# A change to a kernel

A Trainium2 kernel in Tile. Each change is traced through the code before it is run; then its result is given, and at the end why.

## The inputs

From the reference program:

~~~python
D_MODEL = 1024
BATCH = 1
SEQ = 256
DEPTH = 2
N_MIXERS = 2
D_FF = 2816
HG_HEADS = 8
HG_KEY = D_MODEL // HG_HEADS
HG_VAL = D_MODEL // HG_HEADS
HG_CHUNK = 64
FOX_HEADS = 16
FOX_HEAD_DIM = D_MODEL // FOX_HEADS
Q_BLOCK = 128
N_HG_LAYERS = (DEPTH + 1) // 2
N_FOX_LAYERS = DEPTH // 2
EPS = 1e-6
MASK_VALUE = -1e30
MIN_GATE = 1e-30
DEPTH_2 = 1
CHUNK = 64
SB_HEADS = 8
SB_HEAD_DIM = 64
SB_WIDTH = SB_HEADS * SB_HEAD_DIM
DA_HEADS = 4
DA_HEAD_DIM = 64
DA_V_DIM = 2 * DA_HEAD_DIM
DA_QK_WIDTH = DA_HEADS * 2 * DA_HEAD_DIM
DA_V_WIDTH = DA_HEADS * DA_V_DIM
N_SUB = 3
NEG = -1e30
IN_SIZES = (SB_WIDTH, SB_WIDTH, SB_WIDTH, DA_QK_WIDTH, DA_QK_WIDTH, DA_V_WIDTH, D_MODEL, D_MODEL)
IN_WIDTH = sum(IN_SIZES)
IN_SPLITS = tuple(int(v) for v in np.cumsum(IN_SIZES)[:-1])
_drawn_inputs = setup_inputs
def setup_inputs(seed=0):
    out = dict(first_inputs(seed))
    for name, value in second_inputs(seed + 1).items():
        if name != "x":
            out[name + "_2"] = value
    return out
def setup_inputs(seed=0):
    import zlib
    import numpy as np
    out = dict(_drawn_inputs(seed))
    spreads = {}
    factors = {'fox_q_norm_g': 7.245,
     'fox_k_norm_g': 8.0,
     'b_ada_2': 4.715,
     'da_lambda_q1_2': 40.574,
     'da_lambda_k1_2': 64.0,
     'da_lambda_q2_2': 2.96,
     'da_subln_2': 12.908}
    for name, (base, spread) in spreads.items():
        noise = np.random.default_rng([zlib.crc32(name.encode()), seed]).standard_normal(out[name].shape)
        drawn = base * np.exp(spread * noise) if base else spread * noise
        out[name] = __import__('jax').numpy.asarray(drawn.astype(out[name].dtype))
    for name, factor in factors.items():
        out[name] = (out[name] * factor).astype(out[name].dtype)
    return out
~~~

## The kernel

This version passes the check below. Parts that the changes do not touch are left out, as marked.

~~~python
import contextlib
import math
import numpy as np
import concourse.bass as bass
from concourse import mybir
from concourse.masks import make_identity
F32 = mybir.dt.float32
F32R = mybir.dt.float32r
U32 = mybir.dt.uint32
AF = mybir.ActivationFunctionType
ALU = mybir.AluOpType
AX = mybir.AxisListType
PSUM = bass.MemoryType.PSUM
D = 1024
FF = 2816
P = 128
NT = 2
EPS = 1e-6
LN_MIN = math.log(1e-30)
NEG = -1e30
CK = 2
PACING = dict(hg=dict(most=3, pace=3.5, wait=0.0, a=1.6, d=1.1), fox=dict(most=5, pace=1.5, wait=0.1, a=1.4, d=1.4),
              tm=dict(most=4, pace=2.5, wait=0.3, a=0.7, d=1.3))
LEVELS = (64, 32, 16, 8, 4, 2, 1)
SLICES = ((0, 512), (512, 512), (1024, 256), (1280, 512), (1792, 512), (2304, 512))
C_U = 0
C_LM = C_U + 9 * 128
C_FOXM = C_LM + 7 * 64
C_SEL = C_FOXM + 256
C_DIST = C_SEL + 16
C_STR = C_DIST + 384
C_SUF = C_STR + 384
C_WIDE = C_SUF + 128
C_N = C_WIDE + 128
def constants():
# ... lines 36 to 38 left out
    c[:, C_U:C_U + P] = s > t
    for n, l in enumerate(LEVELS):
        mid = (t // (2 * l)) * 2 * l + l
        c[:, C_U + (n + 1) * P:C_U + (n + 2) * P] = np.where(t >= mid, (s >= mid) & (s <= t), (s > t) & (s < mid))
        sec = np.arange(64)
        sec = (sec // l) * 2 * l + l + sec % l
        lo = (sec // (2 * l)) * 2 * l
        c[:, C_LM + n * 64:C_LM + (n + 1) * 64] = (s >= lo[None, :]) & (s < lo[None, :] + l)
    c[:, C_U + 8 * P:C_U + 9 * P] = s <= t
    c[:, C_FOXM + P:C_FOXM + 2 * P] = np.where(t <= s, 0.0, NEG)
    for h in range(16):
        c[h, C_SEL + h] = -1.0
        c[32 + h, C_SEL + h] = -1.0
    for k, (q0, k0) in enumerate(((0, 0), (P, 0), (P, P))):
        qp, kp = s + q0, t + k0
        c[:, C_DIST + k * P:C_DIST + (k + 1) * P] = np.where(kp // 64 <= qp // 64, -np.abs(qp - kp), -1e34)
    for k, (k0, q0) in enumerate(((0, 0), (0, P), (P, P))):
        c[:, C_STR + k * P:C_STR + (k + 1) * P] = (s + k0) < (t + q0)
    c[:, C_SUF:C_SUF + P] = -(s > t).astype(np.float32)
    c[:, C_WIDE:C_WIDE + P] = (s == t) | (s // 32 < t // 32)
    return c
class Program:
    def __init__(self, tc, p, es):
        self.tc, self.nc, self.p = tc, tc.nc, p
        nc = self.nc
        def pool(name, bufs, space=None):
            kw = {} if space is None else {"space": space}
            return es.enter_context(tc.tile_pool(name=name, bufs=bufs, **kw))
        self.const = pool("const", 1)
        self.rawp = pool("raw", 5)
        self.hp = pool("hp", 6)
        self.lp = pool("lp", 6)
        self.up = pool("up", 1)
        self.mod = pool("mod", 5)
        self.w2 = pool("w2", 14)
        self.q2 = pool("q2", 15)
        self.o2 = pool("o2", 8)
        self.w1 = pool("w1", 6)
        self.q1 = pool("q1", 2)
        self.sm = pool("sm", 4)
        self.ad = pool("ad", 3)
        self.acc = pool("acc", 5, PSUM)
        self.tp = pool("tp", 3, PSUM)
        self.ident = self.const.tile([P, P], F32, name="ident")
        make_identity(nc, self.ident)
        self.mhalf = self.const.tile([P, 8], F32, name="mhalf")
        nc.vector.memset(self.mhalf, -0.5)
        self.X = [self.const.tile([P, D], F32, name=f"X{t}") for t in range(NT)]
        for h in range(2):
            nc.sync.dma_start(self.X[0][:, h * 512:(h + 1) * 512], p["x"][:P, h * 512:(h + 1) * 512])
        self.uh = [self.up.tile([P, 8, P], F32R, name=f"uh{t}") for t in range(NT)]
        self.ul = [self.up.tile([P, 8, P], F32R, name=f"ul{t}") for t in range(NT)]
        self.cT = self.const.tile([P, 256], F32R, name="cT")
        nc.gpsimd.memset(self.cT.bitcast(F32), 0.0)
        self.last_silu = None
        self.begin = True
        self.jobs = []
    def side(self):
        while self.jobs:
            if next(self.jobs[0], None) is not None:
                return
            self.jobs.pop(0)
    def t2(self, shape, dt=F32):
        return self.w2.tile([P] + list(shape), dt, name="w2", tag="w2")
    def tq(self, shape, dt=F32):
        return self.q2.tile([P] + list(shape), dt, name="q2", tag="q2")
    def to(self, shape, dt=F32):
        return self.o2.tile([P] + list(shape), dt, name="o2", tag="o2")
    def tq1(self, shape, dt=F32):
        return self.q1.tile([P] + list(shape), dt, name="q1", tag="q1")
    def t1(self, shape, dt=F32):
        return self.w1.tile([P] + list(shape), dt, name="w1", tag="w1")
    def tm(self, shape, dt=F32):
        return self.mod.tile([P] + list(shape), dt, name="mod", tag="mod")
    def ts(self, n, tag):
        return self.sm.tile([P, n], F32, name=tag, tag=tag)
    def tad(self, n, dt=F32):
        return self.ad.tile([P, n], dt, name="ad", tag="ad")
    def bank(self, shape=(512,)):
        return self.tp.tile([P] + list(shape), F32, name="T", tag="T")
    def abank(self, shape=(512,)):
        return self.acc.tile([P] + list(shape), F32, name="acc", tag="acc")
    def split(self, hi, lo, src):
        self.nc.scalar.copy(hi, src)
        self.nc.vector.tensor_sub(lo, src, hi.bitcast(F32))
    def loadw(self, views, shape, spare=False):
        nc = self.nc
        raw = self.rawp.tile([P] + list(shape), F32, name="raw", tag="raw")
        n = shape[-1] // len(views)
        for j, v in enumerate(views):
            nc.sync.dma_start(raw[:, :, j * n:(j + 1) * n], v)
        if shape[0] == 2:
            parts = [(slice(None), j, slice(None)) for j in range(2)]
        else:
            parts = [(slice(None), 0, slice(j * 512, (j + 1) * 512)) for j in range(2)]
        if spare:
            halves = [(self.t2([512], F32R), self.tq([512], F32R)) for _ in parts]
        else:
            H = self.hp.tile([P] + list(shape), F32R, name="H", tag="H")
            L = self.lp.tile([P] + list(shape), F32R, name="L", tag="L")
            halves = [(H[c], L[c]) for c in parts]
        for (h, l), c in zip(halves, parts):
            self.split(h, l, raw[c])
        return halves
    def load_in(self, views, n, spare=8):
        chunks = {}
        def get(k):
            k0 = k // CK * CK
            if k0 not in chunks:
                chunks[k0] = self.loadw([v[k0 * P:(k0 + CK) * P, :].rearrange("(k p) f -> p k f", p=P) for v in views],
                                        [CK, n * len(views)], k0 >= spare)
            return chunks[k0][k - k0]
        return get, n * len(views)
    def mm3(self, out, xh, xl, H, L, first, last):
        mm = self.nc.tensor.matmul
        mm(out, xh, H, start=first, stop=False)
        mm(out, xh, L, start=False, stop=False)
        mm(out, xl, H, start=False, stop=last)
    def project(self, t, W, evac, k0=0, k1=8, state=None):
        get, n = W
        state = {} if state is None else state
        if "A" not in state:
            state["A"] = self.abank()
        A = state["A"]
        for k in range(k0, k1):
            H, L = get(k)
            self.mm3(A[:, :n], self.uh[t][:, k, :], self.ul[t][:, k, :], H, L, k == 0, k == 7)
            work = evac(t, A) if k == 7 else None
            yield 3 * n / 2400.0
            if work:
                yield "load", work
    def transpose_split(self, src, hi, lo, nk):
        for k0 in range(0, nk, 4):
            n = min(4, nk - k0)
            T = self.bank([4, P])
            for j in range(n):
                self.nc.tensor.transpose(T[:, j, :], src[:, (k0 + j) * P:(k0 + j + 1) * P], self.ident)
            self.split(hi[:, k0:k0 + n, :], lo[:, k0:k0 + n, :], T[:, :n, :])
    def rstd(self, ss, n, width):
        r = self.ts(n, f"r{n}")
        self.nc.gpsimd.tensor_scalar(r, ss, 1.0 / width, EPS, op0=ALU.mult, op1=ALU.add)
        r2 = self.ts(n, f"rs{n}")
        self.last_pow = self.nc.gpsimd.tensor_tensor(r2, r, self.mhalf[:, :n], op=ALU.pow)
        return r2
    def brow(self, src, n=D, queue=None):
        b = self.tm([n])
        (queue or self.nc.gpsimd).dma_start(b, src.to_broadcast([P, n]))
        return b
    def norm(self, t, gain, shift=None):
# ... lines 188 to 190 left out
        halves = [slice(h * 512, (h + 1) * 512) for h in range(2)]
        for h, c in enumerate(halves):
            sq = xn[h] if shift is None else self.tq([512])
            nc.scalar.activation(sq, self.X[t][:, c], AF.Square, scale=D ** -0.5, accum_out=s2[:, h:h + 1])
            if shift is not None:
                nc.gpsimd.tensor_tensor(xn[h], self.X[t][:, c], gain[:, c], op=ALU.mult)
        r = self.rstd2(s2)
        for h, c in enumerate(halves):
            if shift is None:
                nc.vector.scalar_tensor_tensor(xn[h], self.X[t][:, c], r, gain[:, c], op0=ALU.mult, op1=ALU.mult)
            else:
                nc.vector.scalar_tensor_tensor(xn[h], xn[h], r, shift[:, c], op0=ALU.mult, op1=ALU.add)
        def transposes():
            for h in range(2):
                self.transpose_split(xn[h], self.uh[t][:, 4 * h:4 * h + 4, :], self.ul[t][:, 4 * h:4 * h + 4, :], 4)
        return transposes
    def rstd2(self, s2):
        r = self.ts(1, "r1")
        self.nc.gpsimd.tensor_scalar(r, s2[:, 0:1], s2[:, 1:2], EPS, op0=ALU.add, op1=ALU.add)
        r2 = self.ts(1, "rs1")
        self.last_pow = self.nc.gpsimd.tensor_tensor(r2, r, self.mhalf[:, :1], op=ALU.pow)
        return r2
    def residual(self, weight):
        def finish(t, Y):
            for h in range(2):
                x = self.X[t][:, h * 512:(h + 1) * 512]
                if weight == 1.0:
                    self.nc.vector.tensor_add(x, x, Y[h])
                else:
                    self.nc.vector.scalar_tensor_tensor(x, Y[h], weight, x, op0=ALU.mult, op1=ALU.add)
        return finish
    def post_norm(self, tiles):
        def finish(t, Y):
# ... lines 224 to 227 left out
            halves = [slice(h * 512, (h + 1) * 512) for h in range(2)]
            for h, c in enumerate(halves):
                nc.scalar.activation(self.tq([512]), Y[h], AF.Square, scale=D ** -0.5, accum_out=s2[:, h:h + 1])
                if h == 1:
                    r = self.rstd2(s2)
                nc.vector.tensor_tensor(z[h], Y[h], gt[:, c], op=ALU.mult)
            for h, c in enumerate(halves):
                nc.vector.scalar_tensor_tensor(self.X[t][:, c], z[h], r, self.X[t][:, c], op0=ALU.mult, op1=ALU.add)
        return finish
    def weave(self, stream, most, pace, wait, a, d):
# ... lines 238 to 240 left out
        def after(chain):
            t = now
            for op in chain.split():
                e, time = op[0], float(op[1:])
                t = max(t + wait, busy[e])
                busy[e] = t + time * stretch[e]
                t += time
            return t + wait * .5
        def met(keys):
            return all(k in done for k in keys)
        while True:
            while queue and len(active) < most and met(queue[0][3]):
                key, gen, at, needs, paced = queue.pop(0)
                at = max([at, free] + [done[k] for k in needs])
                free = at + pace * paced
                active.append([at, key, gen, None])
            for x in active:
                if x[3] is not None and met(x[3]):
                    x[0], x[3] = max([x[0]] + [done[k] for k in x[3]]), None
            ready = [a for a in active if a[3] is None and a[0] <= now]
            flows = not ended and (head is None or met(head) and all(done[k] <= now for k in head))
            if ready and (turn or not flows):
                task = ready[0]
                step = next(task[2], None)
                if step is None:
                    done[task[1]] = task[0]
                    active.remove(task)
# ... lines 268 to 271 left out
                else:
                    now += step[0]
                    ends = after(step[1])
                    task[0] = now + step[2] if len(step) > 2 else ends
                    turn = False
            elif flows:
                head = None
                item = next(stream, None)
                if item is None:
                    ended = True
                elif isinstance(item, float):
# ... lines 283 to 292 left out
            else:
                if ended and not active and not queue:
                    return
                waits = [a[0] for a in active if a[3] is None and a[0] > now]
                if head is not None:
                    waits += [done[k] for k in head if k in done and done[k] > now]
                assert waits, (head, [q[0] for q in queue], [a[1:] for a in active])
                now = min(waits)
    def first_pair(self, W1, W2, evac1, evac2, transposes):
        st = {}
        if self.begin:
            self.begin = False
            st = [{}, {}]
            for k0 in (0, 4):
                for t in range(NT):
                    if (k0, t) == (0, 1):
                        transposes()
                    yield from self.project(t, W1, evac1, k0, k0 + 4, st[t])
            for t in range(NT):
                yield from self.project(t, W2, evac2)
# ... lines 313 to 322 left out
    def spare(self):
        return 4 if self.long else 8
    def pair(self, W1, W2, evac1, evac2, after1, after2, transposes=None):
        if transposes is not None:
            yield from self.first_pair(W1, W2, evac1, evac2, transposes)
            yield from after1
        else:
            for t in range(NT):
                yield from self.project(t, W1, evac1)
            yield from after1
            for t in range(NT):
                yield from self.project(t, W2, evac2)
        yield from after2
    def out_stream(self, hT, w, nk, finish, last, need=None):
        W, Y = {}, {}
        def piece(t, k, halves=(0, 1)):
            if need is not None:
                yield "need", need(t, k)
            if k not in W:
                W[k] = self.loadw([w[k * P:(k + 1) * P, :].rearrange("(k p) f -> p k f", p=P)], [1, D], nk - last <= k < nk - 6)
            if t not in Y:
                Y[t] = [self.abank() for _ in range(2)]
            hi, lo = hT(t, k)
            for h in halves:
                self.mm3(Y[t][h], hi, lo, *W[k][h], k == 0, k == nk - 1)
            yield 3 * 512 * len(halves) / 2400.0
        def tail(k0, n):
            return [(q, (0, 1)) for q in range(k0, nk - n)] + [(q, (h,)) for h in range(2) for q in range(nk - n, nk)]
        k = 0
# ... lines 352 to 360 left out
        after = finish(0, Y[0])
# ... lines 362 to 371 left out
        def transposes(c0, n):
            for t in range(NT):
                hs = [self.t2([4, P], F32R), self.tq([4, P], F32R)]
                self.transpose_split(S.pop((t, c0)), hs[0], hs[1], n // P)
                for j in range(n // P):
                    where[t, c0 // P + j] = [x[:, j, :] for x in hs]
        def run(gen):
            for _ in gen:
                pass
            if c0:
                self.side()
        before = None
        for c0, n in SLICES:
            def gate(t, A):
                s = self.to([512])
                self.last_silu = nc.scalar.activation(s[:, :n], A[:, :n], AF.Silu)
                S[t, c0] = s
            def up(t, A):
                s = S[t, c0]
                nc.vector.tensor_tensor(s[:, :n], s[:, :n], A[:, :n], op=ALU.mult)
# ... lines 392 to 407 left out
    def lnexp(self):
        es = contextlib.ExitStack()
        with contextlib.ExitStack() as a:
            if self.last_silu is not None:
                a.enter_context(self.tc.issue_after(self.last_silu.ins))
            pre = self.nc.scalar.preload_act_table_set("natural_log_exp_and_others")
        es.enter_context(self.tc.issue_after(pre.ins))
        return es
    def log_sigmoid(self, x, n, soft, tile):
        nc = self.nc
        l = tile([n])
        mn = tile([n]) if soft else l
        nc.scalar.activation(l, x, AF.Abs)
        nc.scalar.activation(l, l, AF.Exp, scale=-1.0)
        nc.scalar.activation(l, l, AF.Ln, bias=1.0)
        nc.vector.scalar_tensor_tensor(mn, x, 0.0, l, op0=ALU.min, op1=ALU.subtract)
        if not soft:
            return mn
        return mn, l
    def hgrn2(self, w, gain, w_out, finish):
        nc, p = self.nc, self.p
        U = self.tm([9 * P], F32R)
        raw = self.tm([9 * P])
# ... lines 431 to 439 left out
        def group(g):
            Wqz = self.load_in([w[:, j * D + g * 256:j * D + (g + 1) * 256] for j in (0, 1)], 256)
            Wig = self.load_in([w[:, j * D + g * 256:j * D + (g + 1) * 256] for j in (2, 3)], 256)
            R = {}
# ... lines 444 to 456 left out
            def ig(t, B):
                vg = self.tq([512])
                v, gs = vg[:, :256], vg[:, 256:].rearrange("p (h c) -> p h c", h=2)
                nc.scalar.copy(v, B[:, :256])
                mn = self.log_sigmoid(B[:, 256:], 256, False, self.tq1)
                nc.scalar.activation(mn, mn, AF.Exp)
                nc.vector.tensor_tensor(gs.rearrange("p h c -> p (h c)"), mn, B[:, 256:], op=ALU.mult)
                nc.gpsimd.tensor_tensor(gs, gs, og[:, None, :].to_broadcast([P, 2, P]), op=ALU.mult)
                R["v", t], R["gs", t] = v, gs
                return "a.26 a.26 a.26 a.26 d.34 a.26 d.34 p.6"
# ... lines 467 to 470 left out
        def unit(g, t, R):
            T = self.bank([4, P])
# ... lines 473 to 478 left out
            EKA = R["eka"]
            x0 = 1 - t
            EK, EQ = [[], []], [[], []]
# ... lines 482 to 502 left out
            B = self.bank()
            W = B[:, :256].rearrange("p (h c) -> p h c", h=2)
            SC = [self.bank([3, 2, 64]), B[:, 256:].rearrange("p (n h c) -> p n h c", n=2, h=2)]
            if t == 1:
                X = self.abank([2, P])
                xs = self.t1([2, P])
            for h in range(2):
# ... lines 510 to 514 left out
                for n, l in enumerate(LEVELS[2:]):
                    q2 = EQ[h][x0 + 2 + n].rearrange("p (b h s) -> p b h s", h=2, s=l)[:, :, 1, :]
                    nc.tensor.matmul(SC[n // 3][:, n % 3, h, :].rearrange("p (b s) -> p b s", s=l), EK[h][x0 + 2 + n], q2, start=True, stop=True)
                if t == 1:
                    nc.tensor.matmul(X[:, h, :], EKA[:, h, :], EQ[h][7], start=True, stop=True)
            yield "done", ("scores", 2 * g + t)
            if t == 1:
                nc.scalar.copy(xs, X)
            S = self.t1([2, P])
            nc.vector.tensor_tensor(S, W, wide[:, None, :].to_broadcast([P, 2, P]), op=ALU.mult)
            for n, l in enumerate(LEVELS[2:]):
                nc.vector.copy_predicated(
                    S.rearrange("p g (b h s) -> p g b h s", h=2, s=l)[:, :, :, 1, :],
                    lm[:, 2 + n, :].rearrange("p (b s) -> p b s", s=l)[:, None, :, :].to_broadcast([P, 2, 64 // l, l]),
                    SC[n // 3][:, n % 3].rearrange("p g (b s) -> p g b s", s=l))
            yield 2.0, "a.26 d.34 d.25 d.25 d.25 d.25 d.25", 5.0
            yield "need", [("v", g)]
            O = self.bank([2, P])
            for h in range(2):
                nc.tensor.matmul(O[:, h, :], S[:, h, :], R["v", t][:, h * P:(h + 1) * P], start=True, stop=t == 0)
                if t == 1:
                    nc.tensor.matmul(O[:, h, :], xs[:, h, :], R["v", 0][:, h * P:(h + 1) * P], start=False, stop=True)
            o = self.t1([2, P])
            ss = self.ts(2, "s2")
# ... lines 539 to 546 left out
        def stream():
            for g in range(4):
                yield from group(g)
            yield from self.out_stream(lambda t, k: [x[:, k % 4, :] for x in oT[t][k // 4]], w_out, 8, finish, 6,
                                       need=lambda t, k: [(k // 2, t)])
        self.weave(self.plain(stream()), **PACING["hg"])
    @staticmethod
    def plain(stream):
        return (x for x in stream if not (isinstance(x, tuple) and x[0] == "group"))
    def fox(self, w, bf, qg, kg, w_out, finish):
        nc, p = self.nc, self.p
# ... lines 558 to 564 left out
        sel = self.sm.tile([P, 16], F32R, name="sel", tag="sel", bufs=1)
# ... lines 566 to 570 left out
        zw = [self.t2([8, 48], F32R) for _ in range(2)]
        self.split(*[x.rearrange("p k (j h) -> p k j h", j=3) for x in zw], zraw[:, :, None, :].to_broadcast([P, 8, 3, 16]))
        cT = self.cT
        oT = [[[self.to([4, P], F32R) for _ in range(2)] for _ in range(2)] for _ in range(NT)]
        def forget():
            Z = self.bank([256])[:48]
# ... lines 577 to 579 left out
            l, c = self.t1([256])[:48], self.t1([256])[:48]
            hi = self.t1([256], F32R)[:48]
            nc.scalar.activation(l, Z, AF.Abs, bias=bias[:48])
            nc.scalar.activation(l, l, AF.Exp, scale=-1.0)
            nc.scalar.activation(l, l, AF.Ln, bias=1.0)
            nc.vector.tensor_scalar(c, Z, bias[:48], 0.0, op0=ALU.add, op1=ALU.min)
            nc.vector.tensor_tensor_scan(c, c, l, 0.0, op0=ALU.add, op1=ALU.subtract)
            nc.scalar.copy(cT[:16], c[:16])
            nc.scalar.copy(hi[32:], c[32:])
            nc.vector.tensor_sub(cT[32:48], c[32:], hi[32:].bitcast(F32))
            yield 2.7, "a.26 a.26 a.26 d.5 a.26 d.34"
        def group(g):
            Wqk = self.load_in([w[:, j * D + g * 256:j * D + (g + 1) * 256] for j in (0, 1)], 256)
            Wvg = self.load_in([w[:, j * D + g * 256:j * D + (g + 1) * 256] for j in (2, 3)], 256)
            R = {"kT": self.tq([2, 256]), "sum": [self.ts(4, "sum4") for _ in range(NT)]}
            def qk(t, A):
                qn = self.tq([8, 64])
                nc.scalar.activation(qn.rearrange("p h c -> p (h c)"), A, AF.Square)
                ss = self.ts(8, "ss8")
                nc.vector.tensor_reduce(ss, qn, axis=AX.X, op=ALU.add)
                r = self.rstd(ss, 8, 64)
                nc.vector.tensor_tensor(qn, A.rearrange("p (h c) -> p h c", c=64), r[:, :, None].to_broadcast([P, 8, 64]), op=ALU.mult)
                R["qn", t] = qn
                return "a.48 d.6 d.07 p1.6 d.6"
            def vg(t, B):
                vg = self.tq([512])
                v, sg = vg[:, :256], vg[:, 256:]
                nc.scalar.copy(v, B[:, :256])
                mn = self.log_sigmoid(B[:, 256:], 256, False, self.tq1)
                nc.scalar.activation(sg, mn, AF.Exp)
                R["v", t], R["sg", t] = v, sg
                return "a.26 a.26 a.3 a.3 d.34 a.3"
# ... lines 612 to 617 left out
        def turn(R):
            for t in range(NT):
                T = self.bank([4, P])
                for j in range(4):
                    nc.tensor.transpose(T[:, j, :], R["qn", t].rearrange("p h c -> p (h c)")[:, j * P:(j + 1) * P], self.ident)
                qz = self.tq([2, 2, P])
                nc.gpsimd.memset(qz[64:, :, 0, :], 0.0)
# ... lines 625 to 631 left out
        def unit(g, h, R):
            kT, SUM = R["kT"], R["sum"]
            S = self.abank([384])
            lhs = sel[:, 4 * g + h:4 * g + h + 1].to_broadcast([P, P])
            Pm = self.t2([384])
            tiles = [(t, slice(0, 128) if t == 0 else slice(128, 384), (t + 1) * P) for t in range(NT)]
            for t, c, n in tiles:
                nc.tensor.matmul(S[:, c], R["qz", t][:, h // 2, h % 2, :], kT[:, h // 2, :n], start=True, stop=False)
                nc.tensor.matmul(S[:, c], lhs, cT[:, :n], start=False, stop=True)
            for t, c, n in tiles:
                nm = self.ts(1, "nm")
                nc.vector.tensor_tensor_reduce(Pm[:, c], S[:, c], mask[:, 256 - n:], scale=-1.0, scalar=3e38,
                                               op0=ALU.add, op1=ALU.min, accum_out=nm)
                nc.scalar.activation(Pm[:, c], Pm[:, c], AF.Exp, scale=-1.0, bias=nm, accum_out=SUM[t][:, h:h + 1])
            yield 0.8, "d.22 d.35 a.38 a.49"
            T = self.bank([3, P])
            for j in range(3):
                nc.tensor.transpose(T[:, j, :], Pm[:, j * P:(j + 1) * P], self.ident)
            PT = self.t2([3, P])
            nc.vector.tensor_copy(PT, T)
            yield 0.3, "d.47"
            yield "need", [("v", g)]
            if h == 0:
                R["o"] = self.bank([2, 4, 64])
            O = R["o"]
            vc = slice(64 * h, 64 * h + 64)
            nc.tensor.matmul(O[:, 0, h, :], PT[:, 0, :], R["v", 0][:, vc], start=True, stop=True)
            nc.tensor.matmul(O[:, 1, h, :], PT[:, 1, :], R["v", 0][:, vc], start=True, stop=False)
            nc.tensor.matmul(O[:, 1, h, :], PT[:, 2, :], R["v", 1][:, vc], start=False, stop=True)
            if h < 3:
                yield 0.6, ""
                return
            os = []
            for t in range(NT):
                r = self.ts(4, "rsum4")
                nc.vector.reciprocal(r, SUM[t])
                sg = R["sg", t].rearrange("p (h c) -> p h c", c=64)
                nc.gpsimd.tensor_tensor(sg, sg, r[:, :, None].to_broadcast([P, 4, 64]), op=ALU.mult)
                o = self.t1([256])
                nc.vector.tensor_tensor(o.rearrange("p (h c) -> p h c", c=64), O[:, t], sg, op=ALU.mult)
                os.append(o)
            yield 0.3, "d.1 p.6 d.34 p.6 d.34"
            for t in range(NT):
                self.transpose_split(os[t], *[x[:, 2 * (g % 2):2 * (g % 2) + 2, :] for x in oT[t][g // 2]], 2)
            yield 0.4, "a.26 d.34 a.26 d.34"
        def stream():
            for g in range(4):
                yield from group(g)
            yield from self.out_stream(lambda t, k: [x[:, k % 4, :] for x in oT[t][k // 4]], w_out, 8, finish, 6,
                                       need=lambda t, k: [(k // 2, 3)])
        self.weave(self.plain(stream()), **PACING["fox"])
    def ada_start(self):
        nc, p = self.nc, self.p
        cs = self.const.tile([P, 8], F32, name="cs")
        nc.gpsimd.dma_start(cs, p["c_2"].rearrange("o (k p) -> p (o k)", p=P))
        self.last_silu = nc.scalar.activation(cs, cs, AF.Silu)
        self.cs = cs
        ones = self.const.tile([P, P], F32R, name="onesr")
        nc.vector.memset(ones.bitcast(F32), 1.0)
        self.onesr = ones
    def ada(self, col, use, n=512):
        nc, p = self.nc, self.p
        a = self.tad(n)
        nc.gpsimd.memset(a, 0.0)
        nc.gpsimd.dma_start(a[0:1, :], p["b_ada_2"][:, col:col + n])
        for k0 in range(0, 8, CK):
            raw = self.rawp.tile([P, CK, n], F32, name="raw", tag="raw")
            nc.sync.dma_start(raw, p["w_ada_2"][0, k0 * P:(k0 + CK) * P, col:col + n].rearrange("(k p) f -> p k f", p=P))
            for k in range(CK):
                nc.vector.scalar_tensor_tensor(a, raw[:, k, :], self.cs[:, k0 + k:k0 + k + 1], a, op0=ALU.mult, op1=ALU.add)
            yield 1
        s = [self.tad(n, F32R) for _ in range(2)]
        self.split(s[0], s[1], a)
        yield 1
        T = self.bank()
        for j in range(2):
            nc.tensor.matmul(T[:, :n], self.onesr, s[j], start=j == 0, stop=j == 1)
        use(T[:, :n])
    def ada_jobs(self, i, weight):
        nc, p = self.nc, self.p
        tiles = {}
        def tile(key, row=None):
            if key not in tiles:
                tiles[key] = self.tm([D]) if row is None else self.brow(row)
            return tiles[key]
        def job(part, h):
            c = slice(h * 512, (h + 1) * 512)
            def use(T):
                if part == 0:
                    nc.scalar.copy(tile("shift")[:, c], T)
                else:
                    g = tile("gain" if part == 1 else "post", p["norm_pre_2" if part == 1 else "norm_post_2"][0, i:i + 1, :])[:, c]
                    nc.vector.scalar_tensor_tensor(g, T, 1.0 if part == 1 else weight, g,
                                                   op0=ALU.add if part == 1 else ALU.mult, op1=ALU.mult)
            return self.ada((3 * i + part) * D + h * 512, use)
        return tiles, [[job(part, h) for h in range(2)] for part in range(3)]
    def token_mixer(self, lambda_init, finish):
        nc, p = self.nc, self.p
        w = p["w_in_2"][0]
        cm = self.tm([384 + 384 + 128 + 128 + 128])
        nc.gpsimd.dma_start(cm[:, :896], p["consts"][:, C_DIST:C_DIST + 896])
        dist, strict, suf, none, sub = cm[:, :384], cm[:, 384:768], cm[:, 768:896], cm[:, 896:1024], cm[:, 1024:]
        nc.vector.memset(none, -1.0)
        nc.gpsimd.dma_start(sub, p["da_subln_2"].to_broadcast([P, P]))
        nc.vector.tensor_scalar(sub, sub, 1.0 - lambda_init, None, op0=ALU.mult)
        lv = self.t1([4, 64])
        for j, name in enumerate(("q1", "k1", "q2", "k2")):
            nc.gpsimd.dma_start(lv[:, j, :], p[f"da_lambda_{name}_2"].to_broadcast([P, 64]))
        le = self.ts(2, "le")
        for j in range(2):
            nc.vector.tensor_tensor_reduce(lv[:, 2 * j, :], lv[:, 2 * j, :], lv[:, 2 * j + 1, :], scale=1.0, scalar=0.0,
                                           op0=ALU.mult, op1=ALU.add, accum_out=le[:, j:j + 1])
        nc.scalar.activation(le, le, AF.Exp)
        nlam = self.ts(1, "nlam")
        nc.vector.tensor_sub(nlam, le[:, 1:2], le[:, 0:1])
        nc.vector.tensor_scalar(nlam, nlam, -lambda_init, None, op0=ALU.add)
        def values(c0, key, second=None):
            Wv = self.load_in([w[:, c0:c0 + 512]], 512)
            def evac(t, B):
                v = self.tq([512])
                nc.scalar.copy(v, B)
                V[key, t] = v
                return "a.48"
            if second is None:
                for t in range(NT):
                    yield from self.project(t, Wv, evac)
            else:
                yield from self.first_pair(Wv, second[0], evac, second[1], self.pending)
        def queries_keys(c0, g):
            Wqk = self.load_in([w[:, c0 + j * 512 + g * 256:c0 + j * 512 + (g + 1) * 256] for j in (0, 1)], 256,
                               self.spare() if c0 + g == 0 else 8)
            R = {}
            def evac(t, A):
                R["qk", t] = self.tq([512])
                nc.scalar.copy(R["qk", t], A)
                return "a.48"
            return R, Wqk, evac
        def both(W, evac):
            for t in range(NT):
                yield from self.project(t, W, evac)
                self.side()
        def turn(R, padded, scales):
            plain = R["plain"] = self.tq([2, 256])
            for t in range(NT):
                T = self.bank([4, P])
                for j in range(4):
                    nc.tensor.transpose(T[:, j, :], R["qk", t][:, j * P:(j + 1) * P], self.ident)
                z = R["pad", t] = self.tq([2, 2, P])
                nc.gpsimd.memset(z[64:, :, 0, :], 0.0)
# ... lines 781 to 793 left out
        def stick_breaking(g, h, R):
            qT = R["plain"]
            Z = self.abank([384])
            nc.tensor.matmul(Z[:, 0:256], R["pad", 0][:, h // 2, h % 2, :], qT[:, h // 2, :], start=True, stop=True)
            nc.tensor.matmul(Z[:, 256:384], R["pad", 1][:, h // 2, h % 2, :], qT[:, h // 2, 128:], start=True, stop=True)
            ls, l = self.log_sigmoid(Z, 384, True, self.t2)
            nc.vector.scalar_tensor_tensor(l, Z, 0.0, l, op0=ALU.max, op1=ALU.add)
            nc.gpsimd.tensor_tensor(l, l, strict, op=ALU.mult)
            yield 0.65, "a.37 a.41 a.41 d.47 d.47 p.96"
            L = self.bank([384])
            nc.tensor.matmul(L, suf, l, start=True, stop=False)
            nc.tensor.matmul(L[:, 128:256], none, l[:, 256:384], start=False, stop=True)
            nc.vector.tensor_tensor(ls, ls, L, op=ALU.add)
            nc.scalar.activation(ls, ls, AF.Exp)
            nc.gpsimd.tensor_tensor(ls, ls, strict, op=ALU.mult)
            yield 0.85, "d.47 a.41 p.96"
            if h == 0:
                R["o"] = self.bank([2, 256])
            O = R["o"][64 * (h % 2):64 * (h % 2) + 64, h // 2, :]
            vc = slice(256 * g + 64 * h, 256 * g + 64 * h + 64)
            nc.tensor.matmul(O, V["sb", 0][:, vc], ls[:, 0:256], start=True, stop=False)
            nc.tensor.matmul(O[:, 128:], V["sb", 1][:, vc], ls[:, 256:384], start=False, stop=True)
            if h == 3:
                for t in range(NT):
                    self.split(*[x[:, 2 * g:2 * g + 2, :] for x in yh[t]], R["o"][:, :, t * P:(t + 1) * P])
            yield 0.65, "a.26 d.34 a.26 d.34" if h == 3 else ""
        def slope(g, h):
            return 2.0 ** (-2.0 * (2 * g + h + 1))
        def differential(g, h, R):
            kT = R["plain"]
            E = []
            sums = self.ts(4, "sum4")
            for i in range(2):
                S = self.abank([384])
                e = self.t2([384])
                tiles = [(t, slice(0, 128) if t == 0 else slice(128, 384)) for t in range(NT)]
                for t, c in tiles:
                    nc.tensor.matmul(S[:, c], R["pad", t][:, h, i, :], kT[:, h, :(t + 1) * P], start=True, stop=True)
                for t, c in tiles:
                    nm = self.ts(1, "nm")
                    nc.vector.tensor_tensor_reduce(e[:, c], S[:, c], dist[:, c], scale=-slope(g, h), scalar=3e38,
                                                   op0=ALU.add, op1=ALU.min, accum_out=nm)
                    nc.scalar.activation(e[:, c], e[:, c], AF.Exp, scale=-1.0, bias=nm, accum_out=sums[:, 2 * i + t:2 * i + t + 1])
                E.append(e)
# ... lines 838 to 843 left out
                for t in range(NT):
                    c = slice(0, 128) if t == 0 else slice(128, 384)
                    nc.vector.tensor_scalar(E[1][:, c], E[1][:, c], r[:, 2 + t:3 + t], None, op0=ALU.mult)
                    nc.vector.scalar_tensor_tensor(E[0][:, c], E[0][:, c], r[:, t:t + 1], E[1][:, c], op0=ALU.mult, op1=ALU.add)
            T = self.bank([3, P])
            for j in range(3):
                nc.tensor.transpose(T[:, j, :], E[0][:, j * P:(j + 1) * P], self.ident)
            PT = self.t2([3, P])
            nc.scalar.copy(PT, T)
            yield 0.3, "a.41"
            if h == 0:
                R["o"] = self.bank([2, 2, P])
            O = R["o"]
            vc = slice(256 * g + 128 * h, 256 * g + 128 * h + 128)
            nc.tensor.matmul(O[:, 0, h, :], PT[:, 0, :], V["da", 0][:, vc], start=True, stop=True)
            nc.tensor.matmul(O[:, 1, h, :], PT[:, 1, :], V["da", 0][:, vc], start=True, stop=False)
            nc.tensor.matmul(O[:, 1, h, :], PT[:, 2, :], V["da", 1][:, vc], start=False, stop=True)
            if h == 0:
                yield 0.65, ""
# ... lines 863 to 877 left out
        def gate(br, hf):
            Wg = self.load_in([w[:, 3072 + br * 1024 + hf * 512:3072 + br * 1024 + (hf + 1) * 512]], 512)
            def evac(t, A):
                sg = self.log_sigmoid(A, 512, False, self.tq)
                nc.scalar.activation(sg, sg, AF.Exp)
                SG[br, hf, t] = sg
                return "a.48 a.48 a.48 d.6 a.48"
            yield from both(Wg, evac)
        def branch(br, hf):
            y, wb = ((yh, p["w_branch_sb_2"][0]), (yd, p["w_branch_da_2"][0]))[br]
            yield "need", [("sb", 1, 3)] if br == 0 else [("da", 1, 1)]
            get, _ = self.load_in([wb[:, hf * 512:(hf + 1) * 512]], 512)
            for t in range(NT):
                B = self.abank()
                for k in range(4):
                    H, L = get(k)
                    self.mm3(B, y[t][0][:, k, :], y[t][1][:, k, :], H, L, k == 0, k == 3)
                    yield 3 * 512 / 2400.0
                nc.vector.tensor_tensor(SG[br, hf, t], SG[br, hf, t], B, op=ALU.mult)
                self.side()
        def merge(hf):
            for t in range(NT):
                nc.gpsimd.tensor_tensor(SG[0, hf, t], SG[0, hf, t], SG[1, hf, t], op=ALU.add)
            yield 0.0, "p1.2 p1.2"
            for t in range(NT):
                mg[t][hf] = [self.t2([4, P], F32R) for _ in range(2)]
                self.transpose_split(SG[0, hf, t], *mg[t][hf], 4)
            yield 0.9, "a.48 d.6 a.48 d.6"
# ... lines 906 to 921 left out
                R, W, evac = queries_keys(1536, g)
                yield from both(W, evac)
                yield "start", ("da", g), turn(R, "q", [0.125 / slope(g, h) for h in range(2)]), [], False
                for h in range(2):
                    yield "start", ("da", g, h), differential(g, h, R), [("da", g)], True
                if g == 0:
                    continue
                for hf in range(2):
                    if hf == 1:
                        yield "need", [("da", 0, 1)]
                    for br in range(2):
                        yield from gate(br, hf)
            for hf in range(2):
                for br in range(2):
                    yield from branch(br, hf)
                yield "start", ("m", hf), merge(hf), [], False
            yield from self.out_stream(lambda t, k: [x[:, k % 4, :] for x in mg[t][k // 4]], p["w_out_2"][0], 8, finish, self.lead,
                                       need=lambda t, k: [("m", k // 4)])
        self.weave(self.plain(stream()), **PACING["tm"])
def program(tc, p, stages=None):
    stages = list(range(9)) if stages is None else list(stages)
    with contextlib.ExitStack() as es:
        b = Program(tc, p, es)
        es.enter_context(tc.manual_schedule(engines={mybir.EngineType.PE}))
        plan, mods = {}, []
        if any(i >= 6 for i in stages):
            mods = [b.ada_jobs(i, (0.5, 1.0, 0.5)[i]) for i in range(3)]
            (s0, g0, p0), (s1, g1, p1), (s2, g2, p2) = (m[1] for m in mods)
            plan = {3: s0 + g0, 5: p0 + g1, 6: s1 + p1, 7: s2 + g2, 8: p2}
            b.ada_start()
            for j in sum([plan[s] for s in plan if s not in stages], []):
                for _ in j:
                    pass
        def norm_of(s):
            l, i = divmod(s, 3)
            if l == 2:
                return lambda t: b.norm(t, mods[i][0]["gain"], mods[i][0]["shift"])
            gain = b.brow(p["norm_g"][l, i:i + 1, :], queue=tc.nc.sync if s == 0 else None)
            return lambda t: b.norm(t, gain)
        def finisher(update, following):
            def finish(t, Y):
                update(t, Y)
                if following is not None:
                    return following(t)
                for h in range(2):
                    c = slice(h * 512, (h + 1) * 512)
                    (tc.nc.sync, tc.nc.scalar)[h].dma_start(p["out"][t * P:(t + 1) * P, c], b.X[t][:, c])
            return finish
        start = norm_of(stages[0])
        tc.nc.gpsimd.dma_start(b.X[1], p["x"][P:, :])
        start(0)()
        b.pending = start(1)
        es.enter_context(tc.issue_after(b.last_pow.ins))
        for n, s in enumerate(stages):
            l, i = divmod(s, 3)
            following = norm_of(stages[n + 1]) if n + 1 < len(stages) else None
            b.jobs += plan.get(s, [])
            b.lead = 8 if l == 2 else 6
            b.long = l == 2 and i > 0
            if l == 2:
                finish = finisher(b.post_norm(mods[i][0]), following)
                if i == 1:
                    with b.lnexp():
                        b.token_mixer(0.8 - 0.6 * math.exp(-0.3 * 0), finish)
                else:
                    m = {0: "ffn1", 2: "ffn2"}[i]
                    b.ffn(p[f"{m}_w_gate_2"][0], p[f"{m}_w_up_2"][0], p[f"{m}_w_down_2"][0], finish)
            elif i != 1:
                w = p["ffn_w_in"][l, i // 2]
                b.ffn(w[:, :FF], w[:, FF:], p["ffn_w_out"][l, i // 2], finisher(b.residual(0.5), following))
            else:
                finish = finisher(b.residual(1.0), following)
                with b.lnexp():
                    if l == 0:
                        b.hgrn2(p["hg_w_in"][0], p["hg_out_norm_g"], p["hg_w_out"][0], finish)
                    else:
                        b.fox(p["fox_w_in"][0], p["fox_b_f"], p["fox_q_norm_g"], p["fox_k_norm_g"], p["fox_w_out"][0], finish)
            b.side()
            assert not b.jobs
_INS = ['x', 'norm_g', 'ffn_w_in', 'ffn_w_out', 'hg_w_in', 'hg_out_norm_g', 'hg_w_out', 'fox_w_in', 'fox_b_f',
        'fox_q_norm_g', 'fox_k_norm_g', 'fox_w_out', 'c_2', 'w_ada_2', 'b_ada_2', 'norm_pre_2', 'norm_post_2',
        'ffn1_w_gate_2', 'ffn1_w_up_2', 'ffn1_w_down_2', 'w_in_2', 'da_lambda_q1_2', 'da_lambda_k1_2',
        'da_lambda_q2_2', 'da_lambda_k2_2', 'da_subln_2', 'w_branch_sb_2', 'w_branch_da_2', 'w_out_2',
        'ffn2_w_gate_2', 'ffn2_w_up_2', 'ffn2_w_down_2']
def kernel(**inputs):
    import concourse.bacc as _bacc
    import concourse.tile as _tile
    from concourse.bass_utils import run_bass_kernel_spmd as _run
    nc = _bacc.Bacc("TRN2", target_bir_lowering=False, num_devices=1)
    arrays, p = {}, {}
    for name in _INS:
# ... lines 1013 to 1016 left out
        p[name] = nc.dram_tensor(f"in_{name}", a.shape, mybir.dt.from_np(a.dtype), kind="ExternalInput").ap()
    arrays["consts"] = constants()
    p["consts"] = nc.dram_tensor("consts", arrays["consts"].shape, F32, kind="ExternalInput").ap()
    p["out"] = nc.dram_tensor("out", (NT * P, D), F32, kind="ExternalOutput").ap()
    with _tile.TileContext(nc, schedule_with_timeline_sim=True) as tc:
        program(tc, p)
    r = _run(nc, [arrays], core_ids=[0])
    return r.results[0]["out"].reshape(1, NT * P, D)
~~~

## The check

Each version is built for the chip and then run in the instruction-level simulator with its race detector on. The run must end, and the outputs must be finite and agree with the reference within bounds. A version can fail by a data race, a semaphore race, a deadlock, NaN or inf, wrong values, a read of memory that it has not written, or a refusal by the build. The simulator fills memory that was never written with NaN and refuses most reads of bytes that still belong to an earlier tile. Tile gives a tile its slot at its first write; tiles of one tag take their slots in the order in which the code first writes them, while other ready work may be reordered; a deadlock over slots is found when the kernel is built.

## Change 1, to the kernel above

~~~diff
--- before.py
+++ after.py
@@ -91,6 +91,7 @@
         self.cT = self.const.tile([P, 256], F32R, name="cT")
         nc.gpsimd.memset(self.cT.bitcast(F32), 0.0)
         self.last_silu = None
+        self.last_low = None
         self.begin = True
         self.jobs = []
     def side(self):
@@ -120,7 +121,7 @@
         return self.acc.tile([P] + list(shape), F32, name="acc", tag="acc")
     def split(self, hi, lo, src):
         self.nc.scalar.copy(hi, src)
-        self.nc.vector.tensor_sub(lo, src, hi.bitcast(F32))
+        return self.nc.vector.tensor_sub(lo, src, hi.bitcast(F32))
     def loadw(self, views, shape, spare=False):
         nc = self.nc
         raw = self.rawp.tile([P] + list(shape), F32, name="raw", tag="raw")
@@ -138,7 +139,7 @@
             L = self.lp.tile([P] + list(shape), F32R, name="L", tag="L")
             halves = [(H[c], L[c]) for c in parts]
         for (h, l), c in zip(halves, parts):
-            self.split(h, l, raw[c])
+            self.last_low = self.split(h, l, raw[c])
         return halves
     def load_in(self, views, n, spare=8):
         chunks = {}
@@ -686,27 +687,44 @@
         nc.gpsimd.dma_start(cs, p["c_2"].rearrange("o (k p) -> p (o k)", p=P))
         self.last_silu = nc.scalar.activation(cs, cs, AF.Silu)
         self.cs = cs
+        self.brow0 = self.const.tile([P, 512], F32, name="brow0")
+        nc.gpsimd.memset(self.brow0, 0.0)
         ones = self.const.tile([P, P], F32R, name="onesr")
         nc.vector.memset(ones.bitcast(F32), 1.0)
         self.onesr = ones
-    def ada(self, col, use, n=512):
+    def ada(self, jobs, n=512):
         nc, p = self.nc, self.p
-        a = self.tad(n)
-        nc.gpsimd.memset(a, 0.0)
-        nc.gpsimd.dma_start(a[0:1, :], p["b_ada_2"][:, col:col + n])
-        for k0 in range(0, 8, CK):
+        def load_b(col):
+            nc.gpsimd.dma_start(self.brow0[0:1, :], p["b_ada_2"][:, col:col + n])
+        def load_w(col, k0):
             raw = self.rawp.tile([P, CK, n], F32, name="raw", tag="raw")
             nc.sync.dma_start(raw, p["w_ada_2"][0, k0 * P:(k0 + CK) * P, col:col + n].rearrange("(k p) f -> p k f", p=P))
-            for k in range(CK):
-                nc.vector.scalar_tensor_tensor(a, raw[:, k, :], self.cs[:, k0 + k:k0 + k + 1], a, op0=ALU.mult, op1=ALU.add)
+            return raw
+        load_b(jobs[0][0])
+        raw = load_w(jobs[0][0], 0)
+        yield 1
+        for i, (col, use) in enumerate(jobs):
+            a = self.tad(n)
+            for k0 in range(0, 8, CK):
+                with contextlib.ExitStack() as es:
+                    if self.last_low is not None:
+                        es.enter_context(self.tc.issue_after(self.last_low.ins))
+                    for k in range(CK):
+                        nc.vector.scalar_tensor_tensor(a, raw[:, k, :], self.cs[:, k0 + k:k0 + k + 1],
+                                                       self.brow0 if k0 + k == 0 else a, op0=ALU.mult, op1=ALU.add)
+                if k0 + CK < 8:
+                    raw = load_w(col, k0 + CK)
+                    yield 1
+            if i + 1 < len(jobs):
+                load_b(jobs[i + 1][0])
+                raw = load_w(jobs[i + 1][0], 0)
+            s = [self.tad(n, F32R) for _ in range(2)]
+            self.split(s[0], s[1], a)
             yield 1
-        s = [self.tad(n, F32R) for _ in range(2)]
-        self.split(s[0], s[1], a)
-        yield 1
-        T = self.bank()
-        for j in range(2):
-            nc.tensor.matmul(T[:, :n], self.onesr, s[j], start=j == 0, stop=j == 1)
-        use(T[:, :n])
+            T = self.bank()
+            for j, x in enumerate(s):
+                nc.tensor.matmul(T[:, :n], self.onesr, x, start=j == 0, stop=j == 1)
+            use(T[:, :n])
     def ada_jobs(self, i, weight):
         nc, p = self.nc, self.p
         tiles = {}
@@ -723,7 +741,7 @@
                     g = tile("gain" if part == 1 else "post", p["norm_pre_2" if part == 1 else "norm_post_2"][0, i:i + 1, :])[:, c]
                     nc.vector.scalar_tensor_tensor(g, T, 1.0 if part == 1 else weight, g,
                                                    op0=ALU.add if part == 1 else ALU.mult, op1=ALU.mult)
-            return self.ada((3 * i + part) * D + h * 512, use)
+            return (3 * i + part) * D + h * 512, use
         return tiles, [[job(part, h) for h in range(2)] for part in range(3)]
     def token_mixer(self, lambda_init, finish):
         nc, p = self.nc, self.p
@@ -949,9 +967,10 @@
             (s0, g0, p0), (s1, g1, p1), (s2, g2, p2) = (m[1] for m in mods)
             plan = {3: s0 + g0, 5: p0 + g1, 6: s1 + p1, 7: s2 + g2, 8: p2}
             b.ada_start()
-            for j in sum([plan[s] for s in plan if s not in stages], []):
-                for _ in j:
-                    pass
+            for s in plan:
+                if s not in stages:
+                    for _ in b.ada(plan[s]):
+                        pass
         def norm_of(s):
             l, i = divmod(s, 3)
             if l == 2:
@@ -975,7 +994,7 @@
         for n, s in enumerate(stages):
             l, i = divmod(s, 3)
             following = norm_of(stages[n + 1]) if n + 1 < len(stages) else None
-            b.jobs += plan.get(s, [])
+            b.jobs += [b.ada(plan[s])] if s in plan else []
             b.lead = 8 if l == 2 else 6
             b.long = l == 2 and i > 0
             if l == 2:
~~~

### Trace

1. The hunks in order:
- `__init__` adds `self.last_low = None`.
- `split` returns its `tensor_sub` handle.
- `loadw` stores that handle as `last_low`.
- `ada_start` adds `brow0`, `[P, 512]` F32, in the `const` pool, with a GpSimd memset.
- `ada` takes a list of jobs. It holds a `raw` tile over a yield, reads the bias from `brow0`, and orders its VectorE work with `issue_after`. Its tags are `raw` (5), `ad` (3) and `T` (3, PSUM).
- `job` returns a pair `(col, use)` instead of a generator.
- `program` builds one generator per stage, both for absent stages and for `b.jobs`.

2. Progress of the side work. The old generator yields 4 times for weights and once after the split, so 4 jobs give 20 yields and finish on call 21. The new one yields once at the start. Each job then yields at k0=0, 2, 4 and again after the split, so 4 jobs give 17 yields and finish on call 18. For `8: p2` the old count is call 11 and the new count is 1+8 yields, call 10. `side` pops on `None` as before, so `assert not b.jobs` is reached with fewer calls needed.

3. Does `use` run in time for `mods[i][0]["shift"]`? In stage 6 the list is `s1 + p1`. Job 0: call 1 loads, calls 2, 3 and 4 do k0=0, 2 and 4, call 5 does k0=6 and the split, and call 6 runs `use`. Call 6 also does k0=0 of job 1, whose `use` comes at call 10, against call 11 before. Stage 7 completes `s2 + g2` at call 18 against 21. No dictionary key appears later than before.

4. Values of one job. At k0=0, k=0 the addend is `self.brow0`, and the output `a` is fully written as [P, 512]. For k=1 to 7 the addend is `a`. Row 0 of `brow0` holds the bias and rows 1 to 127 hold the memset zero. The all-ones matmul then sums the 128 partitions, which adds the bias once, as `a[0:1, :]` did. The scalar columns `cs[:, k0 + k]` match the rows `k0 * P` onward. `raw` for k0+2 is assigned only after both products of k0 are traced. The last trip, k0=6, loads nothing further for its own column.

5. Reuse of `brow0`. For i=0 the first product reads it, and `load_b(jobs[1][0])` is traced after k0=6. Could that DMA overtake the read? The read of `brow0` and the partition-0 write overlap on a tracked tile, so Tile emits the WAR wait; the next product has the RAW wait on the DMA. The initial memset against the first DMA is WAW on the same tile. Between stages the generators run one after another, so the same tracking applies.

6. Slots of `raw`. One side tile R0 is loaded, and the main stream may call `loadw` many times before R0 is read. Can those calls need R0's slot? Four slots remain. Each main tile is read by two splits traced immediately after its load, so each gives its slot back without waiting for R0's product. A sixth tile takes whichever slot came free. The side stream never holds two unread tiles: at k0=2 the products of `raw` precede `load_w(col, 4)`. The next job's k0=0 load likewise follows the k0=6 products.

7. The new edge. `issue_after(self.last_low.ins)` makes the products follow the newest `loadw` subtraction on VectorE. Could that subtraction wait on the products? It needs its own raw slot (step 6) and an `L` slot, which older matmuls free. PE is under manual order, and those matmuls are traced earlier than the ada matmuls. All the listed edges lead backwards. The `with` block contains no yield, so the context cannot leak into the main stream.

8. Tag `ad`. The sequence is a, s0, s1, a', s0', s1'. a' takes the slot of a once the two reads in `split` finish; s0' and s1' follow the two matmuls of job i, which are traced before a' is first written. PSUM use stays at one `bank()` per job, with start on j=0 and stop on j=1.

9. Legality of the new operands. VectorE reads three SBUF operands that all start at partition 0: `raw`, the pointer scalar `cs`, and `brow0`. `brow0` is F32. GpSimd memset and DMA both reach SBUF. No engine rule is touched.

10. Space, in bytes per partition, since the pools are large and `brow0` adds 512·4 = 2048.
- `const`: ident 512, mhalf 32, X 8192, cT 1024, cs 32, onesr 512, brow0 2048 = 12352.
- `up`: 4·4096 = 16384.
- `raw`: 5·4096 = 20480.
- `hp` and `lp`: 6·4096 each = 49152.
- `mod`: 5·4608 = 23040, from `[9 * P]` and the 1152-wide `cm`.
- `w2`: 14·2048 = 28672. `q2`: 15·2048 = 30720. `o2`: 8·2048 = 16384.
- `w1`: 6·1024 = 6144. `q1`: 2·1024 = 2048. `ad`: 3·2048 = 6144.
The running sums are 28736, 49216, 98368, 121408, 150080, 180800, 197184, 203328, 205376 and 211520.

11. The `sm` pool has 4 buffers per tag, and SBUF tiles are padded to 32 bytes per partition. Tags visible in printed lines are r1, rs1, s2, r8, rs8, ss8, sum4, nm, rsum4, le and nlam. Those are 11·4·32 = 1408, and `sel` with `bufs=1` adds 64, giving 1472. The total is 211520 + 1472 = 212992.

12. What is the limit? The Trainium skill's SBUF page gives 224 KiB active less 16 KiB of descriptor scratch, about 208 KiB, which is 212992. The visible tiles already fill it. Left-out lines can only add tags or enlarge tiles. The body of `unit` in `hgrn2` after `ss = self.ts(2, "s2")` is left out, as is the tile behind `bias` in `forget`, so their sizes cannot be read. `rstd` names its tags by n (`f"r{n}"`), and a call with n=2 would add r2 and rs2, 2·4·32 = 256.

13. Does the version before fit under the same sum? 212992 − 2048 = 210944 leaves about 1,900 bytes for the unseen small tiles, consistent with its passing. After the change that margin is gone. Any one further 32-byte tile under a new tag anywhere in SBUF overruns. `bias[:48]` must be a tile somewhere; it is free of cost only if it borrows an existing tag.

14. Ranking. Steps 2 to 9 show no race, cycle, missing key or wrong value. The only place that fails is space: the 2048-byte `brow0` uses the whole remaining margin by the printed tiles alone. A build refusal for lack of space is the likely first failure. It rests on the 32-byte padding, on the limit being about 208 KiB, and on at least one unseen small tile. Should it fit, a pass is the expected result, with the held `raw` tile as the riskiest access, closed by the four other slots.

Verdict before the run: the build refuses it (chance of passing: 27 in 100).

### Result

The version was refused by the build.

~~~text
ValueError: Not enough space for pool "ad" with 6 kb per partition, max_allocated=0 in MemoryType.SB. There was 5.59375 kb per partition left
  Pool allocated at kernel.py:66
  line 1041, in kernel: program(tc, p)
  line 961, in program: with contextlib.ExitStack() as es:
~~~

## Trying a fix

Steps 10 to 14 found it: pool "ad" needs 6144 bytes, 5.59375 kb or 5728 remain, so the kernel is 416 short because of the 2048-byte `brow0`. Eight broadcast columns of `onesr` return 480 bytes and preserve the change, with no buffer count cut.

~~~diff
--- before.py
+++ after.py
@@ -690,7 +690,7 @@
         self.brow0 = self.const.tile([P, 512], F32, name="brow0")
         nc.gpsimd.memset(self.brow0, 0.0)
-        ones = self.const.tile([P, P], F32R, name="onesr")
+        ones = self.const.tile([P, 8], F32R, name="onesr")
         nc.vector.memset(ones.bitcast(F32), 1.0)
-        self.onesr = ones
+        self.onesr = ones[:, 0:1].to_broadcast([P, P])
     def ada(self, jobs, n=512):
         nc, p = self.nc, self.p
~~~

The constant shrinks from 512 to 32 bytes per partition, so "ad" finds 6208 bytes for its 6144. `fox` already passes an F32R column broadcast to `[P, P]` as a stationary operand, so the matmul should keep its values. The 64 spare bytes suffice if `ad` is the last SBUF pool. The remaining risk is a slot cycle or ordering fault in the held `raw` tile and the new edges, which the build refusal kept untested. Chance of passing: 84 in 100.

The patched version passed the check.

The run confirms that the space now suffices and that the check meets no second fault; the patched version was not run on a chip. The patch cures the overrun for the check, since `onesr` really shrinks and `brow0` stays. It broadcasts one column, `ones[:, 0:1]`, of a tile eight columns wide, and not eight columns as the text before the diff puts it. It gives up no buffer and no part of the change, only the stored full-width ones tile. That the margin is exactly 64 bytes was not shown. Another place to mend is `brow0` itself, at the cost of that part of the change.

## Why change 1 failed

All SBUF pools that are open at the same time must together fit in a partition. That rule comes from the message, and the usable size of about 208 KiB from the Trainium skill's SBUF page. Before the change the 2048 bytes of `brow0` were free, which left "ad" with 1632 bytes beyond its need and so protected the kernel.

On a chip. The build refuses this version, so no program exists and nothing reaches a chip.

The trace in hindsight. Steps 10 to 13, which decide the case, hold with the limit taken as about 208 KiB. Under a limit of about 212,800 bytes, the shortage puts the total at about 213,200 bytes, so the left-out lines hold a few hundred bytes of tiles beyond the sum of step 11. Step 12 rested on those lines: it named r2 and rs2, 256 bytes, and a tile behind `bias`, without being able to read them. The result shows, under that limit, that unprinted tiles exist, but not which ones they are. Steps 2 to 9 concern order, slots and values; the refused version never ran, and the patched version keeps those lines and met no fault in them under the check.

To carry over. When a change adds a tile to a pool in a kernel whose SBUF is nearly full, add up every pool open at the same time in padded bytes per partition, small tags included, and compare with about 208 KiB. The pool named in the refusal may be only the last one placed, not the one that grew.
